# A change to a kernel

A Trainium2 kernel in raw Bass. Each change is traced through the code before it is run; then its result is given, and at the end why.

## The inputs

From the reference program:

~~~python
D_MODEL = 1024
BATCH = 1
SEQ = 512
DEPTH = 1
RET_HEADS = 4
RET_QK_DIM = 128
RET_V_DIM = 256
RET_CHUNK = 128
RET_QK_WIDTH = RET_HEADS * RET_QK_DIM
RET_V_WIDTH = RET_HEADS * RET_V_DIM
ROPE_BASE = 10000.0
SGU_GROUPS = 4
SGU_GROUP_DIM = 256
SGU_CHUNK = 128
SGU_WIDTH = SGU_GROUPS * SGU_GROUP_DIM
IN_WIDTHS = (RET_QK_WIDTH, RET_QK_WIDTH, RET_V_WIDTH, RET_V_WIDTH, SGU_WIDTH, SGU_WIDTH, D_MODEL, D_MODEL)
IN_WIDTH = 7168
IN_SPLITS = (512, 1024, 2048, 3072, 4096, 5120, 6144)
PEER_HEADS = 8
PEER_N_KEYS = 128
PEER_N_EXPERTS = PEER_N_KEYS * PEER_N_KEYS
PEER_KEY_DIM = 256
PEER_HALF = PEER_KEY_DIM // 2
PEER_TOPK = 16
PEER_TOKEN_BLOCK = 128
N_MOD = 6
EPS = 1e-6
_first_inputs = first_inputs
_narrow_inputs = first_inputs
DEPTH_2 = 2
CTX_LEN = 256
GRID_W = 64
BLOCK = 128
WINDOW = 128
NEG_INF = -1e30
H_A = 8
HKV_A = 2
G_A = H_A // HKV_A
HD_A = 64
SCALE_A = HD_A ** -0.5
H_B = 8
Q_LORA = 384
KV_LORA = 256
NOPE_B = 64
ROPE_B = 32
V_B = 64
W_C = 512
def setup_inputs(seed=0):
    out = dict(first_inputs(seed))
    for name, value in second_inputs(seed + 1).items():
        if name != "x":
            out[name + "_2"] = value
    return out
def setup_inputs(seed=0):
    import zlib
    import numpy as np
    out = dict(_drawn_inputs(seed))
    spreads = {}
    factors = {'c_2': 2.751,
     'ctx_2': 42.282,
     'c_ctx_2': 41.87,
     'b_mod_2': 8.0,
     'g_pre_2': 8.0,
     'g_post_2': 8.0,
     'sink_2': 8.0,
     'g_qa_2': 64.0,
     'w_qb_2': 37.139,
     'g_kva_2': 64.0,
     'w_kvb_2': 36.604,
     'conv_w_2': 2.753}
    for name, (base, spread) in spreads.items():
        noise = np.random.default_rng([zlib.crc32(name.encode()), seed]).standard_normal(out[name].shape)
        drawn = base * np.exp(spread * noise) if base else spread * noise
        out[name] = jnp.asarray(drawn.astype(out[name].dtype))
    for name, factor in factors.items():
        out[name] = (out[name] * factor).astype(out[name].dtype)
    return out
~~~

## The kernel

This version passes the check below. Parts that the changes do not touch are left out, as marked.

~~~python
import numpy as np
import concourse.bass as bass
from concourse import mybir
from contextlib import ExitStack
P = 128
D = 1024
T = 512
C = 256
A = T + C
KD = D // P
TX, TA = T // P, A // P
EPS = 1e-6
RET_H, RET_DK, RET_DV = 4, 128, 256
PH, PK, NK = 8, 16, 128
NEG = -3.0e38
MASKED = -1e30
LAYERS = 2
HA, HDA, HB, NOPE, ROPE, VB = 8, 64, 8, 64, 32, 64
QKB = NOPE + ROPE
QL, KVL = 3, 2
IN_SIZES = (512, 128, 128, 512, 384, 256, 32, 512, 512, 512, 512, 512, 1024, 1024, 1024)
IN_NAMES = ("qa", "ka", "va", "za", "qlb", "kvlb", "krb", "zb", "bc", "cc", "uc", "zc", "ga", "gb", "gc")
IN_AT = dict(zip(IN_NAMES, np.concatenate([[0], np.cumsum(IN_SIZES)[:-1]]).tolist()))
QN_AT = 2
RING = 8
QUAD, QUADS = 32, 4
# ... lines 27 to 70 left out
CONSTS = [("ident", 128), ("perm128", 128), ("permA", 128), ("iota128", 128)]
# ... lines 72 to 81 left out
    def chunk(self, key, what, split=True):
        n = len(self.chunks)
        self.chunk_at[key] = n
        self.chunks.append(what)
        self.free.append(None)
        if split:
            self.split_at[key] = self.split_of[n] = len(self.splits)
            self.splits.append(n)
    def mod(self, count=1):
        for _ in range(min(count, MODS - len(self.mods))):
            self.mods.append(len(self.chunks))
            self.chunk(("mod", len(self.mods) - 1), ("mod", len(self.mods) - 1), False)
    def job(self, key, owner, frees=()):
        j = Job()
        j.key, j.owner, j.fill, j.rank = key, owner, len(self.jobs), self.ranks[owner]
        j.bank = j.fill % RING
        j.before = self.jobs[j.fill - RING] if j.fill >= RING else None
# ... lines 99 to 107 left out
def units(kind, l):
    out = []
    for heads in ([(h, h + 4) for h in range(4)] if kind == "A" else [(h,) for h in range(HB)]):
        for qb in range(TX):
            lo, hi = (max(qb - 1, 0), min(qb + 2, TX)) if kind == "A" else (0, TX)
            out += [(h, qb, lo, hi) for h in heads]
# ... lines 114 to 124 stand in the diff
        for f in range(n):
            p.chunk((key, f), (*what, f))
            for c in cols:
                p.job((key, f, c), owner, [(key, f)] if c == cols[-1] else [])
# ... lines 129 to 167 left out
    for name, at in (("g_ret", 2048), ("u", 3072)):
# ... lines 169 to 178 left out
    for gate, at, name in (("gate_a", 5120, "ret_out"), ("gate_b", 6144, "sgu_out")):
# ... lines 180 to 216 left out
    for l in range(LAYERS):
        upd = l < LAYERS - 1
        xc = ("x", "c") if upd else ("x",)
# ... lines 220 to 223 left out
        def queries_a():
            for i in range(6):
                if i < 5:
# ... lines 227 to 230 left out
                    if both:
# ... lines 232 to 258 stand in the diff
            if h + 1 < HB:
# ... lines 260 to 262 left out
        def project(h):
# ... lines 264 to 266 left out
                p.job(("hq", l, h, "c"), "A", [] if h % 2 == 0 else [("hb", l, h)])
# ... lines 268 to 275 stand in the diff
                        p.job(("yt", b, l, f, c), "V")
# ... lines 277 to 291 left out
        def queries_b():
# ... lines 293 to 308 left out
            for t in range(TA):
                p.job(("vb", l, t), "A", [("vb", l)] if t == TA - 1 else [])
                if t == 0:
                    p.job(("qn", l), "A")
# ... lines 313 to 322 stand in the diff
                p.chunk((name, l, f), ("in2", l, IN_AT[name], f))
                for c in xc:
# ... lines 325 to 340 left out
    def inc(self, sem):
        self.made[sem.name] = self.made.get(sem.name, 0) + 1
        self.last = sem
        return 1
    def own(self):
        return self.last, self.at(self.last, self.made[self.last.name])
    def next(self, sem, n=1):
        self.taken[sem.name] = self.taken.get(sem.name, 0) + n
        return self.at(sem, self.taken[sem.name])
    def filling(self, filled, key):
        return self.at(filled, self.plan.by_key[key].fill + 1)
    def reading(self, sem, key):
        return self.at(sem, self.plan.by_key[key].rank + 1)
# ... lines 354 to 358 left out
def build(nc, plan, d, out):
# ... lines 360 to 367 left out
    with ctx:
        def sb(name, shape, dt=f32):
            return ctx.enter_context(nc.sbuf_tensor(name, shape, dt))
        vec = sb("vec", [P, NVEC])
        consts = {n: sb(n, [P, w]) for n, w in CONSTS}
# ... lines 373 to 381 left out
        rt = sb("rt", [P, A])
# ... lines 383 to 391 stand in the diff
        rs = sb("rs", [P, TX])
        warm = sb("warm", [P, 5])
# ... lines 394 to 396 left out
        def place(name, at, *dims, dt=f32):
            assert at + int(np.prod(dims)) <= POOL, name
            return nc.alloc_sbuf_tensor_at(name, [P, *dims], dt, offset=pool0 + 4 * at)
# ... lines 400 to 402 left out
        bank = [ctx.enter_context(nc.psum_tensor(f"bank{b}", [P, 512], f32)) for b in range(RING)]
        def sem(name):
            return ctx.enter_context(nc.semaphore(name))
        filled = sem("filled")
        act_read, dve_read = sem("act_read"), sem("dve_read")
        act_step, dve_step = sem("act_step"), sem("dve_step")
# ... lines 409 to 445 left out
        qk_ready, kx_ready = sem("qk_ready"), sem("kx_ready")
        kr_ready = sem("kr_ready")
# ... lines 448 to 453 stand in the diff
            return vec[:, VEC[name] + k:VEC[name] + k + n]
        def col(t, tt):
            return t[:, tt * P:(tt + 1) * P]
# ... lines 457 to 504 left out
        B0 = X0 + 12288
# ... lines 506 to 509 left out
        SrowB, PTB = place("SrowB", B0 + 6144, 3, A), place("PTB", B0 + 8448, 2, TA, P)
        QH, KH = place("QH", B0 + 9984, 2, A), place("KH", B0 + 11520, 2, A)
        KH2 = place("KH2", B0 + 19200, 2, A)
# ... lines 513 to 519 stand in the diff
        yT = place("yT", B0, 4, A)
        y2h, y2l = place("y2h", B0 + 3072, 4, A, dt=f32r), place("y2l", B0 + 6144, 4, A, dt=f32r)
# ... lines 522 to 525 left out
        OS = place("OS", B0 + 6144, KD, A)
        cosA, sinA, cosB, sinB = (tab[:, k * T:(k + 1) * T] for k in range(4))
# ... lines 528 to 542 stand in the diff
        def _(sp):
# ... lines 544 to 648 left out
        def _(pe):
# ... lines 650 to 669 left out
            def product(key, out_cols, pairs, rows=P, tiles=None, per=1):
                def calls(b):
                    for n, (a, r) in enumerate(pairs):
                        if tiles is not None and n % per == 0:
                            pe.wait_ge(tiles, k.next(tiles))
                        yield nc.tensor.matmul(b[0:rows, out_cols], a, r, start=n == 0, stop=n == len(pairs) - 1)
                fill(key, calls)
            def linear(key, chunk, src, cols, rows=P, tiles=None):
                wh, wl = halves(chunk)
                pairs = []
                for j in range(KD):
                    pairs += three((wh[:, j, 0:rows], wl[:, j, 0:rows]), [h[:, j, cols] for h in src])
                product(key, slice(0, cols.stop - cols.start), pairs, rows, tiles, 3)
# ... lines 683 to 712 left out
                def calls(b):
                    for j in range(n):
                        pe.wait_ge(sq_ready, k.next(sq_ready))
                        for g in range(QUADS):
                            yield nc.tensor.matmul(b[QUAD * g:QUAD * (g + 1), 0:q], ones[:, 0:QUAD],
                                                   src(j)[:, g * q:(g + 1) * q], start=j == 0, stop=j == n - 1)
# ... lines 719 to 740 left out
                    def calls(b, h=h, e=e):
                        for jt in range(TX):
                            yield nc.tensor.matmul(
                                b[:, jt * P:T], Vr[:, jt, h * RET_DV + e * P:h * RET_DV + (e + 1) * P],
                                ST[:, h % 2, jt, jt * P:T], start=jt == 0, stop=jt == TX - 1)
# ... lines 746 to 776 left out
                def calls(b, f=f):
                    for n in range(TX):
                        yield nc.tensor.matmul(col(b, n), SV[:, n, f * P:(f + 1) * P], ws[:, f // 2, :],
                                               start=True, stop=True)
# ... lines 781 to 799 left out
                        def calls(b, half=half):
                            for j in range(4):
                                yield nc.tensor.transpose(col(b, j), col(XW[:, 4 * half + j, :], SPARSE),
                                                          consts["ident"][:, :])
# ... lines 804 to 806 left out
                    def calls(b, f=f - 1):
                        for t in range(TX):
                            yield nc.tensor.matmul(col(b, t), col(Q2[:, f % 2, :], t), sub[:, f, :],
                                                   start=True, stop=True)
# ... lines 811 to 816 left out
                def calls(b):
                    for t in range(4):
                        yield nc.tensor.matmul(col(b, t), hotB[:, n % HOTS, t, :], hotA[:, n % HOTS, t, :],
                                               start=True, stop=True)
# ... lines 821 to 823 left out
                def calls(b):
                    for n, src in enumerate((kk1, kk2, gg)):
                        yield nc.tensor.transpose(col(b, n), src.rearrange("p a b -> p (a b)"), consts["ident"][:, :])
# ... lines 827 to 850 left out
                nc.tensor.transpose(bank[sums[dd].bank][:, TN:T], acc[:, 0, dd * P:(dd + 1) * P], consts["ident"][:, :])\
# ... lines 852 to 879 left out
            for l in range(LAYERS):
# ... lines 881 to 887 left out
                def queries_a():
                    for i in range(6):
                        if i < 5:
                            f = KEY_FIRST[i]
                            linear(("qa", l, f, "x"), ("qa", l, f), H2, xcols("x"))
                            if upd or f == 4:
                                linear(("qa", l, f, "c"), ("qa", l, f), H2, xcols("c"))
                        if i:
# ... lines 896 to 909 stand in the diff
                    wk = w[:, QL * P:(QL + KVL) * P].rearrange("p (k n) -> p k n", k=KVL)
                    for c in xc:
                        rows_ = P if c == "x" else QKB
                        product(("hq", l, h, c), slice(0, T if c == "x" else C),
                                [(wq[:, j, 0:rows_], LAT[:, j, xcols(c)]) for j in range(QL)], rows_)
# ... lines 915 to 971 stand in the diff
                            def calls(bk, c=c, f=f):
                                for n_, t in enumerate(range(0, TX) if c == "x" else range(TX, TA)):
                                    yield nc.tensor.transpose(col(bk, n_), col(spread_at(f), t),
                                                              consts["ident"][:, :])
# ... lines 976 to 1010 left out
                for t in range(TA):
# ... lines 1012 to 1015 left out
# ... lines 1016 to 1025 stand in the diff
                        for c in xc:
                            linear((name, l, f, c), (name, l, f), H2, xcols(c))
                merge(2)
                for f in range(8):
                    for c in xc:
                        linear((("wo", l), f, c), (("wo", l), f), H2, xcols(c),
                               tiles=t_split if f == 0 and c == "x" else None)
# ... lines 1033 to 1042 left out
        def _(act):
# ... lines 1044 to 1067 left out
            def filled_at(key):
                ahead(key)
                return k.filling(filled, key)
            def dve_at(key):
                ahead(key)
                return k.reading(dve_read, key)
            def out_of(key, dst, src_cols, func=ACT.Copy, rows=P, **kw):
                act.wait_ge(filled, filled_at(key))
                j = plan.by_key[key]
                assert j.owner == "A" and k.made.get(act_read.name, 0) == j.rank, key
                src = src_cols(bank[j.bank]) if callable(src_cols) else bank[j.bank][0:rows, src_cols]
                act.activation(dst, src, func, **kw).then_inc(act_read, k.inc(act_read))
# ... lines 1080 to 1257 left out
            for l in range(LAYERS):
# ... lines 1259 to 1279 left out
                def queries_a():
                    for i, f in enumerate(KEY_FIRST):
                        if i >= 3:
                            act.wait_ge(dve_read, dve_at(("qap", l, KEY_FIRST[i - 3])))
                        dst = qA[:, f, :] if f < 4 else kA[:, 0, :]
# ... lines 1285 to 1294 stand in the diff
                        old = max(n for n, u in enumerate(us) if u[0] == h - 2)
                        act.wait_ge(filled, filled_at(("S", "B", l, old, 1)))
# ... lines 1297 to 1300 left out
                    for c in ("x", "c") if h % 2 == 0 else ():
                        n_ = T if c == "x" else C
                        act.wait_ge(filled, filled_at(("hk", l, h, c)))
                        act.activation(keys_of(h + 1)[0:NOPE, xcols(c)],
                                       bank[plan.by_key[("hk", l, h, c)].bank][NOPE:2 * NOPE, 0:n_], ACT.Copy)\
                            .then_inc(act_step, k.inc(act_step))
# ... lines 1307 to 1317 stand in the diff
                                project(us[s][0] + 1)
                        if 2 <= s <= n + 1:
                            u = s - 2
# ... lines 1321 to 1348 stand in the diff
                    merge(b)
                def merge(b):
                    for f in range(8):
                        if f >= 2:
                            act.wait_ge(dve_read, dve_at(("br", b, l, f - 2, xc[-1])))
# ... lines 1354 to 1380 left out
                for t in range(TA):
                    out_of(("vb", l, t), vB[:, t, :], slice(0, 512))
                    if t == 0:
# ... lines 1384 to 1393 stand in the diff
                        if f >= 2:
# ... lines 1395 to 1426 left out
        def _(dve):
# ... lines 1428 to 1469 left out
            def act_at(key):
                ahead(key)
                return k.reading(act_read, key)
            def bank_of(key):
                ahead(key)
                dve.wait_ge(filled, k.filling(filled, key))
                j = plan.by_key[key]
                assert j.owner == "V" and k.made.get(dve_read.name, 0) == j.rank, key
                return bank[j.bank]
            def low_tile(dst, src, hi):
                dve.wait_ge(t_hi, k.next(t_hi))
                v.tensor_tensor(dst, src, hi.bitcast(f32), ALU.subtract).then_inc(t_split, k.inc(t_split))
# ... lines 1482 to 1485 left out
            dve.wait_ge(*k.own())
# ... lines 1487 to 1492 stand in the diff
                    m, bias = mod[:, lo:hi, 0], V("bias", lo, hi - lo)
                else:
                    m, bias = mod[:, lo:hi, 1:3], V("bias", lo, hi - lo).unsqueeze(2).to_broadcast([P, hi - lo, 2])
                v.tensor_tensor(m, m, bias, ALU.add).then_inc(dve_step, k.inc(dve_step))
                dve.wait_ge(*k.own())
            def inverted(key, r_, w):
                dve.wait_ge(act_read, act_at(key))
                v.reciprocal(r_[:, 0:w // QUADS], r_[:, 0:w // QUADS]).then_inc(norm_ready, k.inc(norm_ready))
# ... lines 1501 to 1897 left out
            for l in range(LAYERS):
# ... lines 1899 to 1908 left out
                def queries_a():
                    for i, f in enumerate(KEY_FIRST):
                        dst = qA[:, f, :] if f < 4 else kA[:, 0, :]
                        tmp = SG[:, i % 2, 0:T]
                        dve.wait_ge(act_read, act_at(("qa", l, f, "x")))
                        v.tensor_tensor(dst[:, 0:T], R4[:, i % 3, :], cosA, ALU.mult)\
                            .then_inc(dve_step, k.inc(dve_step))
                        v.tensor_tensor(tmp, bank_of(("qap", l, f))[:, :], sinA, ALU.mult)\
# ... lines 1917 to 1923 stand in the diff
                        us = units("B", l)
                        old = max(n for n, u in enumerate(us) if u[0] == h - 2)
                        dve.wait_ge(filled, k.filling(filled, ("S", "B", l, old, 1)))
# ... lines 1927 to 1932 left out
                    dve.wait_ge(kr_ready, k.next(kr_ready))
# ... lines 1934 to 1967 stand in the diff
# ... lines 1968 to 1975 left out
                        if s >= 3:
                            u = s - 3
# ... lines 1978 to 1991 stand in the diff
                                .then_inc(dve_step, k.inc(dve_step))
                            dve.wait_ge(*copied)
                            v.tensor_tensor(y_, b[r0:r0 + VB, 0:P], y_, ALU.add).then_inc(dve_read, k.inc(dve_read))
# ... lines 1995 to 2048 left out
                for j in range(QL):
# ... lines 2050 to 2059 stand in the diff
                    if f < 2:
# ... lines 2061 to 2063 left out
                    for c, z0, n_ in spans:
                        dve.wait_ge(act_read, act_at(("cc", l, f, c)))
                        v.tensor_tensor(z[:, z0:z0 + n_], bank_of(("uc", l, f, c))[:, 0:n_],
                                        C1[:, f % 2, xcols(c)], ALU.mult).then_inc(dve_read, k.inc(dve_read))
# ... lines 2068 to 2115 left out
    kind, rest = what[0], what[1:]
# ... lines 2117 to 2121 left out
    if kind in ("w_in", "w_ret_out", "w_sgu_out", "w_out", "peer_w_q"):
        at = rest[0] + rest[1] * P
        return tiles_of(a[kind][0][:, at:at + P])
    if kind == "in2":
        at = rest[1] + (rest[2] * P if len(rest) > 2 else 0)
# ... lines 2127 to 2166 left out
def swap(n, half, at=0):
# ... lines 2168 to 2175 left out
    consts = np.concatenate([np.eye(P, dtype=f), swap(P, 64), swap(P, 32),
                             np.tile(np.arange(P, dtype=f), (P, 1))], axis=1)
    pos = np.arange(T, dtype=f)
    inv = (f(10000.0) ** (-np.arange(64, dtype=f) * f(2.0) / f(128))).astype(f)
# ... lines 2180 to 2186 left out
        row, c = np.repeat(np.arange(T // 64, dtype=f), 64), np.tile(np.arange(64, dtype=f), T // 64)
# ... lines 2188 to 2196 left out
    band = np.where(np.abs(j - (i + P)) <= P, 0.0, MASKED).astype(f)
# ... lines 2198 to 2206 left out
    for n, row in plan.row_of.items():
# ... lines 2208 to 2214 left out
    consts, tab1, tab2 = shape_constants()
# ... lines 2216 to 2235 left out
~~~

## The check

Each version is built for the chip and then run in the instruction-level simulator with its race detector on. The run must end, and the outputs must be finite and agree with the reference within bounds. A version can fail by a data race, a semaphore race, a deadlock, NaN or inf, wrong values, a read of memory that it has not written, or a refusal by the build. The simulator fills memory that was never written with NaN and refuses most reads of bytes that still belong to an earlier tile.

## Change 1, to the kernel above

~~~diff
--- before.py
+++ after.py
@@ -114,11 +114,8 @@
         if l == 0:
             out += [(h, TX + c, 0, 0) for c in range(C // P) for h in heads]
     return out
-def scores_at(kind, us, s):
-    if s >= len(us) or (kind == "A" and s % 2):
-        return []
-    new = (s, s + 1) if kind == "A" else (s,)
-    return [(u, part) for part in (range(2) if us[s][3] > us[s][2] else (1,)) for u in new]
+def scores_of(us, *new):
+    return [(u, part) for part in (range(2) if us[new[0]][3] > us[new[0]][2] else (1,)) for u in new]
 def make_plan():
     p = Plan()
     def lin(key, what, owner, n, cols=("x",)):
@@ -232,27 +229,48 @@
                         p.job(("qa", l, f, "c"), "A", [("qa", l, f)])
                 if i:
                     p.job(("qap", l, KEY_FIRST[i - 1]), "V")
+        def values_a():
             p.chunk(("va", l), ("in2", l, IN_AT["va"]))
             p.job(("va", l, "x"), "A")
             p.job(("va", l, "c"), "A", [("va", l)])
-            for c in ("x", "c"):
-                p.job(("vat", l, c), "A")
-        def attend(kind):
-            us = units(kind, l)
+        def rows_out(kind, us, u):
+            _, _, lo, hi = us[u]
+            p.job(("T", kind, l, u, 0), "A")
+            if hi - lo + 2 > 4:
+                p.job(("T", kind, l, u, 1), "A")
+        def attend_a():
+            us = units("A", l)
+            n = len(us) // 2
+            for i in range(n + 2):
+                for u, part in scores_of(us, 2 * i, 2 * i + 1) if i < n else ():
+                    p.job(("S", "A", l, u, part), "V")
+                if i == 1:
+                    values_a()
+                if i == n + 1:
+                    z_gate(0, 1)
+                if i >= 2:
+                    p.job(("Y", "A", l, i - 2), "V")
+                if i == n:
+                    z_gate(0, 0)
+                if 1 <= i <= n:
+                    for u in (2 * i - 2, 2 * i - 1):
+                        rows_out("A", us, u)
+                if i == 1:
+                    for c in ("x", "c"):
+                        p.job(("vat", l, c), "A")
+        def attend_b():
+            us = units("B", l)
             n = len(us)
             for s in range(n + 3):
                 if s < n:
-                    if kind == "B" and us[s][1] == 0:
+                    if us[s][1] == 0:
                         heads(us[s][0])
-                for u, part in scores_at(kind, us, s):
-                    p.job(("S", kind, l, u, part), "V")
+                    for u, part in scores_of(us, s):
+                        p.job(("S", "B", l, u, part), "V")
                 if 2 <= s <= n + 1:
-                    _, _, lo, hi = us[s - 2]
-                    p.job(("T", kind, l, s - 2, 0), "A")
-                    if hi - lo + 2 > 4:
-                        p.job(("T", kind, l, s - 2, 1), "A")
+                    rows_out("B", us, s - 2)
                 if s >= 3:
-                    p.job(("Y", kind, l, s - 3), "V")
+                    p.job(("Y", "B", l, s - 3), "V")
         def heads(h):
             if h == 0:
                 project(0)
@@ -268,8 +286,13 @@
             if h % 2 == 0:
                 p.job(("hk", l, h, "x"), "A")
                 p.job(("hk", l, h, "c"), "A", [("hb", l, h)])
+        def z_gate(b, f):
+            p.chunk((("z", b, l), f), ("za", l, f) if b == 0 else ("in2", l, IN_AT["zb"], f))
+            for c in xc:
+                p.job((("z", b, l), f, c), "A", [(("z", b, l), f)] if c == xc[-1] else [])
         def branch(b):
-            lin(("z", b, l), ("za", l) if b == 0 else ("in2", l, IN_AT["zb"]), "A", 4, xc)
+            for f in range(2 if b == 0 else 0, 4):
+                z_gate(b, f)
             if b < 2:
                 for f in range(4):
                     for c in xc:
@@ -313,10 +336,10 @@
                 if t == QN_AT:
                     spreads(("qn", l))
         queries_b()
-        attend("B")
+        attend_b()
         branch(1)
         queries_a()
-        attend("A")
+        attend_a()
         branch(0)
         for f in range(4):
             for name, owner in (("cc", "A"), ("uc", "V"), ("bc", "V"), ("zc", "A")):
@@ -383,9 +406,9 @@
         rk = sb("rk", [P, A])
         cond = nc.alloc_sbuf_tensor_at("cond", [P, D], f32, offset=rt0 + 4 * T)
         tab = sb("tab", [P, 4096])
+        nsink = sb("nsink", [P, 16])
         mx = sb("mx", [P, 8, 2])
         nm = sb("nm", [P, 8])
-        es = sb("es", [P, 8])
         sm = sb("sm", [P, 8])
         inv = sb("inv", [P, TA, 8])
         mv = sb("mv", [P, TX, 2])
@@ -448,6 +471,7 @@
         row_ready, p_ready = sem("row_ready"), sem("p_ready")
         lat_ready = sem("lat_ready")
         c_ready = sem("c_ready")
+        sink_in, sink_ready = sem("sink_in"), sem("sink_ready")
         os_ready, os_summed = sem("os_ready"), sem("os_summed")
         block = ctx.enter_context(nc.Block())
         def V(name, k=0, n=1):
@@ -513,7 +537,10 @@
         vB = place("vB", B0 + 13056, TA, 512)
         YT = place("YT", B0 + 16128, 4, A)
         qA, kA = place("qA", B0 + 1536, 4, A), place("kA", B0 + 4608, 1, A)
-        SrowA, PTA = place("SrowA", B0 + 5376, 3, A), place("PTA", B0 + 7680, 2, TA, P)
+        SrowA = place("SrowA", B0 + 5376, 3, A)
+        PTA = [place("PTA0", B0, 2, TX + 1, P), place("PTA1", B0 + 7680, 2, TX + 1, P)]
+        nmA, smA, esA = (place(n_, B0 + 20736 + 48 * i_, TA, HA) for i_, n_ in enumerate(("nmA", "smA", "esA")))
+        mxA = place("mxA", B0 + 20880, 8)
         M4 = place("M4", B0 + 9216, KD, A)
         vA = place("vA", B0 + 15360, TA, P)
         vT = place("vT", B0 + 7680, 1, A)
@@ -528,15 +555,12 @@
         band = tab[:, 4 * T:4 * T + 3 * P]
         Srow = {n_: [t_[:, r, :] for r in range(3)] + [tab[:, 2560:2560 + A]]
                 for n_, t_ in (("A", SrowA), ("B", SrowB))}
-        PT = {"A": PTA, "B": PTB}
         def lat_sq(j):
             return SrowB[:, j, :] if j < 3 else PTB[:, :, :, :].rearrange("p a b c -> p a (b c)")[:, j - 3, :]
         def spread_at(f):
             return (SG, SG2)[f // 2][:, f % 2, :]
         def keys_of(h):
             return (KH, KH2)[h % 4 // 2][:, h % 2, :]
-        def place_of(kind, h):
-            return (h % 4, h // 4) if kind == "A" else (h // 2, h % 2)
         def xcols(c):
             return slice(0, T) if c == "x" else slice(T, A)
         @block.sync
@@ -896,14 +920,62 @@
                             f = KEY_FIRST[i - 1]
                             pe.wait_ge(act_read, k.reading(act_read, ("qa", l, f, "x")))
                             product(("qap", l, f), slice(0, T), [(consts["permA"][:, :], R4[:, (i - 1) % 3, :])])
+                def values_a():
                     for c in ("x", "c"):
                         linear(("va", l, c), ("va", l), H2, xcols(c))
+                def values_out():
                     pe.wait_ge(act_read, k.reading(act_read, ("va", l, "c")))
                     for c, tiles in (("x", range(0, TX)), ("c", range(TX, TA))):
                         def calls(b, tiles=tiles):
                             for n, t in enumerate(tiles):
                                 yield nc.tensor.transpose(col(b, n), col(vT[:, 0, :], t), consts["ident"][:, :])
                         fill(("vat", l, c), calls)
+                def rows_out(kind, us, u):
+                    tiles = us[u][3] - us[u][2] + 2
+                    pe.wait_ge(p_ready, k.next(p_ready))
+                    for part in range(2):
+                        t0, t1 = 4 * part, min(tiles, 4 * part + 4)
+                        if t1 > t0:
+                            def calls(b, t0=t0, t1=t1):
+                                for t in range(t0, t1):
+                                    yield nc.tensor.transpose(col(b, t - t0), col(Srow[kind][u % 4], t),
+                                                              consts["ident"][:, :])
+                            fill(("T", kind, l, u, part), calls)
+                def attend_a():
+                    us = units("A", l)
+                    n = len(us) // 2
+                    for i in range(n + 2):
+                        if i < n and us[2 * i][1] == 0:
+                            pe.wait_ge(qk_ready, k.next(qk_ready, 1 if i else 2))
+                        for u, part in scores_of(us, 2 * i, 2 * i + 1) if i < n else ():
+                            h, qb, lo, hi = us[u]
+                            p0 = HDA * (h // 4)
+                            q, kk = col(qA[p0:p0 + HDA, h % 4, :], qb), kA[p0:p0 + HDA, 0, :]
+                            keys = kk[:, T:A] if part else kk[:, lo * P:hi * P]
+                            product(("S", "A", l, u, part), slice(0, C if part else (hi - lo) * P), [(q, keys)])
+                        if i == 1:
+                            values_a()
+                        if i == n + 1:
+                            z_gate(0, 1)
+                        if i >= 2:
+                            j = i - 2
+                            lo, hi = us[2 * j][2:]
+                            tiles = list(range(lo, hi)) + [TX, TX + 1]
+                            pe.wait_ge(act_read, k.reading(act_read, ("T", "A", l, 2 * j + 1, 1 if len(tiles) > 4 else 0)))
+                            def calls(b, j=j, tiles=tiles):
+                                for n_, t in enumerate(tiles):
+                                    for s in range(2):
+                                        r_ = slice(HDA * s, HDA * (s + 1))
+                                        yield nc.tensor.matmul(b[r_, 0:P], vA[:, t, r_], PTA[j % 2][:, s, n_, :],
+                                                               start=n_ == 0, stop=n_ == len(tiles) - 1)
+                            fill(("Y", "A", l, j), calls)
+                        if i == n:
+                            z_gate(0, 0)
+                        if 1 <= i <= n:
+                            for u in (2 * i - 2, 2 * i - 1):
+                                rows_out("A", us, u)
+                        if i == 1:
+                            values_out()
                 def project(h):
                     w = whole(("hb", l, h))
                     wq = w[:, 0:QL * P].rearrange("p (k n) -> p k n", k=QL)
@@ -915,57 +987,42 @@
                     for c in ("x", "c") if h % 2 == 0 else ():
                         product(("hk", l, h, c), slice(0, T if c == "x" else C),
                                 [(wk[:, j, :], LAT[:, QL + j, xcols(c)]) for j in range(KVL)])
-                def attend(kind):
-                    us = units(kind, l)
+                def attend_b():
+                    us = units("B", l)
                     n = len(us)
                     for s in range(n + 3):
-                        if kind == "A" and s < n and us[s][1] == 0 and us[s][0] < 4:
-                            pe.wait_ge(qk_ready, k.next(qk_ready, 1 if s else 2))
-                        if kind == "B" and s < n and us[s][1] == 0:
+                        if s < n and us[s][1] == 0:
                             h = us[s][0]
                             if h == 0:
                                 project(0)
                             if h + 1 < HB:
                                 project(h + 1)
                             pe.wait_ge(qk_ready, k.next(qk_ready))
-                        for u, part in scores_at(kind, us, s):
+                        for u, part in scores_of(us, s) if s < n else ():
                             h, qb, lo, hi = us[u]
-                            if kind == "A":
-                                p0 = HDA * (h // 4)
-                                q, kk = col(qA[p0:p0 + HDA, h % 4, :], qb), kA[p0:p0 + HDA, 0, :]
-                            else:
-                                q, kk = col(QH[0:QKB, h % 2, :], qb), keys_of(h)[0:QKB, :]
+                            q, kk = col(QH[0:QKB, h % 2, :], qb), keys_of(h)[0:QKB, :]
                             keys = kk[:, T:A] if part else kk[:, lo * P:hi * P]
-                            product(("S", kind, l, u, part), slice(0, C if part else (hi - lo) * P), [(q, keys)])
+                            product(("S", "B", l, u, part), slice(0, C if part else (hi - lo) * P), [(q, keys)])
                         if 2 <= s <= n + 1:
-                            u = s - 2
-                            _, _, lo, hi = us[u]
-                            tiles = hi - lo + 2
-                            pe.wait_ge(p_ready, k.next(p_ready))
-                            for part in range(2):
-                                t0, t1 = 4 * part, min(tiles, 4 * part + 4)
-                                if t1 > t0:
-                                    def calls(b, t0=t0, t1=t1, u=u):
-                                        for t in range(t0, t1):
-                                            yield nc.tensor.transpose(col(b, t - t0), col(Srow[kind][u % 4], t),
-                                                                      consts["ident"][:, :])
-                                    fill(("T", kind, l, u, part), calls)
+                            rows_out("B", us, s - 2)
                         if s >= 3:
                             u = s - 3
                             h, qb, lo, hi = us[u]
                             tiles = list(range(lo, hi)) + [TX, TX + 1]
-                            pe.wait_ge(act_read, k.reading(act_read, ("T", kind, l, u, 1 if len(tiles) > 4 else 0)))
-                            v_ = vA[:, :, HDA * (h // 4):] if kind == "A" else vB[:, :, VB * h:]
+                            pe.wait_ge(act_read, k.reading(act_read, ("T", "B", l, u, 1 if len(tiles) > 4 else 0)))
+                            v_ = vB[:, :, VB * h:]
                             def calls(b, u=u, v_=v_, tiles=tiles):
                                 for n_, t in enumerate(tiles):
                                     p0 = VB * (n_ % 2)
-                                    yield nc.tensor.matmul(b[p0:p0 + VB, 0:P], v_[:, t, 0:VB], PT[kind][:, u % 2, n_, :],
+                                    yield nc.tensor.matmul(b[p0:p0 + VB, 0:P], v_[:, t, 0:VB], PTB[:, u % 2, n_, :],
                                                            start=n_ < 2, stop=n_ >= len(tiles) - 2)
-                            fill(("Y", kind, l, u), calls)
+                            fill(("Y", "B", l, u), calls)
+                def z_gate(b, f):
+                    for c in xc:
+                        linear((("z", b, l), f, c), (("z", b, l), f), H2, xcols(c))
                 def branch(b):
-                    for f in range(4):
-                        for c in xc:
-                            linear((("z", b, l), f, c), (("z", b, l), f), H2, xcols(c))
+                    for f in range(2 if b == 0 else 0, 4):
+                        z_gate(b, f)
                     for f in range(4):
                         pe.wait_ge(inv_ready, k.next(inv_ready))
                         for c in xc:
@@ -1016,10 +1073,10 @@
                     if t == QN_AT:
                         spread_norm(("qn", l), rt, A if upd else T)
                 pe.wait_ge(lat_ready, k.next(lat_ready, QL))
-                attend("B")
+                attend_b()
                 branch(1)
                 queries_a()
-                attend("A")
+                attend_a()
                 branch(0)
                 for f in range(4):
                     for name in ("cc", "uc", "bc", "zc"):
@@ -1285,10 +1342,43 @@
                         out_of(("qa", l, f, "x"), R4[:, i % 3, :], slice(0, T))
                         if upd or f == 4:
                             out_of(("qa", l, f, "c"), dst[:, T:A], slice(0, C))
-                    for c in ("x", "c"):
-                        out_of(("va", l, c), vT[:, 0, xcols(c)], slice(0, T if c == "x" else C))
-                    out_of(("vat", l, "x"), vA[:, 0:TX, :], lambda b: b[:, :].rearrange("p (t n) -> p t n", t=TX))
-                    out_of(("vat", l, "c"), vA[:, TX:TA, :], lambda b: b[:, 0:C].rearrange("p (t n) -> p t n", t=2))
+                def attend_a():
+                    us = units("A", l)
+                    n = len(us) // 2
+                    for i in range(n + 2):
+                        for s in range(2):
+                            if i < n:
+                                u = 2 * i + s
+                                h, qb, lo, hi = us[u]
+                                row = Srow["A"][u % 4][:, 0:(hi - lo) * P + C]
+                                act.wait_ge(dve_read, dve_at(("S", "A", l, u, 1)))
+                                act.activation(row, row, ACT.Exp, scale=-1.0, bias=nmA[:, qb, h:h + 1],
+                                               accum_out=smA[:, qb, h:h + 1]).then_inc(p_ready, k.inc(p_ready))
+                            if i == 1 and s == 0:
+                                for c in ("x", "c"):
+                                    out_of(("va", l, c), vT[:, 0, xcols(c)], slice(0, T if c == "x" else C))
+                            if i == n and s == 0:
+                                z_gate(0, 0)
+                            if 1 <= i <= n:
+                                u = 2 * i - 2 + s
+                                tiles = us[u][3] - us[u][2] + 2
+                                if i >= 3:
+                                    act.wait_ge(filled, filled_at(("Y", "A", l, i - 3)))
+                                for part in range(2):
+                                    t0, t1 = 4 * part, min(tiles, 4 * part + 4)
+                                    if t1 > t0:
+                                        out_of(("T", "A", l, u, part),
+                                               PTA[(i - 1) % 2][:, s, t0:t1, :].rearrange("p a b -> p (a b)"),
+                                               slice(0, (t1 - t0) * P))
+                        if i == 1:
+                            out_of(("vat", l, "x"), vA[:, 0:TX, :], lambda b: b[:, :].rearrange("p (t n) -> p t n", t=TX))
+                            out_of(("vat", l, "c"), vA[:, TX:TA, :], lambda b: b[:, 0:C].rearrange("p (t n) -> p t n", t=2))
+                        if i == n:
+                            act.wait_ge(sink_in, k.next(sink_in))
+                            act.activation(esA[:, 0:w // P, :], esA[:, 0:w // P, :], ACT.Exp)\
+                                .then_inc(sink_ready, k.inc(sink_ready))
+                        if i == n + 1:
+                            z_gate(0, 1)
                 def project(h):
                     if h >= 2:
                         us = units("B", l)
@@ -1307,11 +1397,11 @@
                         act.wait_ge(*k.own())
                         out_of(("hk", l, h, c), keys_of(h)[0:NOPE, xcols(c)], slice(0, n_), rows=NOPE)
                     act.activation(keys_of(h)[NOPE:QKB, :], KR[NOPE:QKB, 0, :], ACT.Copy).then_inc(kr_ready, k.inc(kr_ready))
-                def attend(kind):
-                    us = units(kind, l)
+                def attend_b():
+                    us = units("B", l)
                     n = len(us)
                     for s in range(n + 3):
-                        if s < n and kind == "B" and us[s][1] == 0:
+                        if s < n and us[s][1] == 0:
                             if us[s][0] == 0:
                                 project(0)
                             if us[s][0] + 1 < HB:
@@ -1321,28 +1411,27 @@
                             _, _, lo, hi = us[u]
                             tiles = hi - lo + 2
                             if u >= 2:
-                                act.wait_ge(filled, filled_at(("Y", kind, l, u - 2)))
+                                act.wait_ge(filled, filled_at(("Y", "B", l, u - 2)))
                             for part in range(2):
                                 t0, t1 = 4 * part, min(tiles, 4 * part + 4)
                                 if t1 > t0:
-                                    out_of(("T", kind, l, u, part),
-                                           PT[kind][:, u % 2, t0:t1, :].rearrange("p a b -> p (a b)"),
+                                    out_of(("T", "B", l, u, part),
+                                           PTB[:, u % 2, t0:t1, :].rearrange("p a b -> p (a b)"),
                                            slice(0, (t1 - t0) * P))
                         if s < n:
                             h, qb, lo, hi = us[s]
                             W = (hi - lo) * P + C
                             m = s % 8
                             act.wait_ge(row_ready, k.next(row_ready))
-                            if kind == "A":
-                                act.activation(es[:, m:m + 1], V("sink", l * 8 + h), ACT.Exp, bias=nm[:, m:m + 1])\
-                                    .then_inc(act_step, k.inc(act_step))
-                            row = Srow[kind][s % 4][:, 0:W]
+                            row = Srow["B"][s % 4][:, 0:W]
                             act.activation(row, row, ACT.Exp, bias=nm[:, m:m + 1], accum_out=sm[:, m:m + 1])\
                                 .then_inc(p_ready, k.inc(p_ready))
+                def z_gate(b, f):
+                    for c in xc:
+                        out_of((("z", b, l), f, c), yT[:, f, xcols(c)], slice(0, T if c == "x" else C), ACT.Silu)
                 def branch(b):
-                    for f in range(4):
-                        for c in xc:
-                            out_of((("z", b, l), f, c), yT[:, f, xcols(c)], slice(0, T if c == "x" else C), ACT.Silu)
+                    for f in range(2 if b == 0 else 0, 4):
+                        z_gate(b, f)
                     for f in range(4):
                         act.wait_ge(dve_read, dve_at(("yt", b, l, f, xc[-1])))
                         high_tile(y2h[:, f, 0:w], yT[:, f, 0:w])
@@ -1384,10 +1473,10 @@
                         root(("qn", l), rt, w, QL * P)
                     if t == QN_AT:
                         spread_norm(("qn", l), rt, w)
-                attend("B")
+                attend_b()
                 branch(1)
                 queries_a()
-                attend("A")
+                attend_a()
                 branch(0)
                 for f in range(5):
                     if f < 4:
@@ -1487,6 +1576,7 @@
             for n, g in ((0, 3), (1, 2), (1, 3)):
                 v.memset(epsx[QUAD * g:QUAD * (g + 1), n:n + 1], QUAD * QUAD * EPS).then_inc(dve_step, k.inc(dve_step))
             dve.wait_ge(vec_loaded, 16)
+            v.tensor_scalar(nsink[:, :], V("sink", 0, 16), -1.0, None, ALU.mult).then_inc(dve_step, k.inc(dve_step))
             def biased(lo, hi):
                 dve.wait_ge(mod_used, hi)
                 if lo < MODS1:
@@ -1917,7 +2007,45 @@
                             .then_inc(dve_read, k.inc(dve_read))
                         dve.wait_ge(*k.own())
                         v.tensor_tensor(dst[:, 0:T], dst[:, 0:T], tmp, ALU.add).then_inc(qk_ready, k.inc(qk_ready))
-                    dve.wait_ge(act_read, act_at(("vat", l, "c")))
+                def attend_a():
+                    us = units("A", l)
+                    n = len(us) // 2
+                    for i in range(n + 2):
+                        if 2 <= i < n:
+                            u = 2 * i - 3
+                            dve.wait_ge(filled, k.filling(filled, ("T", "A", l, u, 1 if us[u][3] - us[u][2] > 2 else 0)))
+                        for u, part in scores_of(us, 2 * i, 2 * i + 1) if i < n else ():
+                            h, qb, lo, hi = us[u]
+                            nl = (hi - lo) * P
+                            at, n_ = (nl, C) if part else (0, nl)
+                            b = bank_of(("S", "A", l, u, part))
+                            m0 = (lo - qb + 1) * P
+                            add = band[:, P:P + 1].to_broadcast([P, n_]) if part else band[:, m0:m0 + nl]
+                            least = nsink[:, l * 8 + h:l * 8 + h + 1]
+                            if part and nl:
+                                dve.wait_ge(dve_read, k.reading(dve_read, ("S", "A", l, u, 0)))
+                                least = mxA[:, u % 8:u % 8 + 1]
+                            v.tensor_tensor_reduce(Srow["A"][u % 4][:, at:at + n_], b[:, 0:n_], add, -HDA ** -0.5, least,
+                                                   ALU.add, ALU.min,
+                                                   nmA[:, qb, h:h + 1] if part else mxA[:, u % 8:u % 8 + 1])\
+                                .then_inc(dve_read, k.inc(dve_read))
+                        if i == n - 1:
+                            dve.wait_ge(*k.own())
+                            v.tensor_tensor(esA[:, 0:w // P, :], nmA[:, 0:w // P, :],
+                                            V("sink", l * 8, 8).unsqueeze(1).to_broadcast([P, w // P, 8]), ALU.add)\
+                                .then_inc(sink_in, k.inc(sink_in))
+                        if i >= 2:
+                            h, qb, _, _ = us[2 * (i - 2)]
+                            v.tensor_copy(YT[:, h, qb * P:(qb + 1) * P], bank_of(("Y", "A", l, i - 2))[:, 0:P])\
+                                .then_inc(dve_read, k.inc(dve_read))
+                    dve.wait_ge(p_ready, k.next(p_ready, 2 * n))
+                    dve.wait_ge(sink_ready, k.next(sink_ready))
+                    v.tensor_tensor(smA[:, 0:w // P, :], smA[:, 0:w // P, :], esA[:, 0:w // P, :], ALU.add)\
+                        .then_inc(dve_step, k.inc(dve_step))
+                    dve.wait_ge(*k.own())
+                    v.reciprocal(inv[:, 0:w // P, :].rearrange("p q (f s) -> p q s f", s=2),
+                                 smA[:, 0:w // P, :].rearrange("p q (s f) -> p q s f", s=2))\
+                        .then_inc(dve_step, k.inc(dve_step))
                 def project(h):
                     b = bank_of(("hq", l, h, "x"))
                     if h >= 2:
@@ -1934,34 +2062,28 @@
                     q_ = QH[NOPE:QKB, h % 2, 0:T]
                     v.tensor_tensor(q_, q_, t_[NOPE:QKB, 0:T], ALU.add)\
                         .then_inc(qk_ready, k.inc(qk_ready))
-                def attend(kind):
-                    us = units(kind, l)
+                def attend_b():
+                    us = units("B", l)
                     n = len(us)
-                    scale = HDA ** -0.5 if kind == "A" else QKB ** -0.5
                     for s in range(n + 3):
-                        if s < n and kind == "B" and us[s][1] == 0:
+                        if s < n and us[s][1] == 0:
                             if us[s][0] == 0:
                                 project(0)
                             if us[s][0] + 1 < HB:
                                 project(us[s][0] + 1)
-                        new = scores_at(kind, us, s)
+                        new = scores_of(us, s) if s < n else ()
                         if s >= 4 and new:
                             old = new[-1][0] - 4
                             lo4, hi4 = us[old][2:]
-                            dve.wait_ge(filled, k.filling(filled, ("T", kind, l, old, 1 if hi4 - lo4 > 2 else 0)))
+                            dve.wait_ge(filled, k.filling(filled, ("T", "B", l, old, 1 if hi4 - lo4 > 2 else 0)))
                         for u, part in new:
                             h, qb, lo, hi = us[u]
                             nl = (hi - lo) * P
-                            row, m = Srow[kind][u % 4], u % 8
-                            low_ = V("sink", l * 8 + h) if kind == "A" else NEG
+                            row, m = Srow["B"][u % 4], u % 8
                             at, n_ = (nl, C) if part else (0, nl)
-                            b = bank_of(("S", kind, l, u, part))
-                            if kind == "A" and part == 0:
-                                m0 = (lo - qb + 1) * P
-                                add = band[:, m0:m0 + nl]
-                            else:
-                                add = band[:, P:P + 1].to_broadcast([P, n_])
-                            v.tensor_tensor_reduce(row[:, at:at + n_], b[:, 0:n_], add, scale, low_, ALU.add,
+                            b = bank_of(("S", "B", l, u, part))
+                            add = band[:, P:P + 1].to_broadcast([P, n_])
+                            v.tensor_tensor_reduce(row[:, at:at + n_], b[:, 0:n_], add, QKB ** -0.5, NEG, ALU.add,
                                                    ALU.max, mx[:, m, part:part + 1])\
                                 .then_inc(dve_read, k.inc(dve_read))
                             if not part:
@@ -1978,14 +2100,10 @@
                             h, qb, lo, hi = us[u]
                             m = u % 8
                             dve.wait_ge(p_ready, k.next(p_ready))
-                            if kind == "A":
-                                v.tensor_tensor(sm[:, m:m + 1], sm[:, m:m + 1], es[:, m:m + 1], ALU.add)\
-                                    .then_inc(dve_step, k.inc(dve_step))
-                                dve.wait_ge(*k.own())
-                            f, half = place_of(kind, h)
+                            f, half = h // 2, h % 2
                             r0, o0 = half * VB, (1 - half) * VB
                             y_ = YT[r0:r0 + VB, f, qb * P:(qb + 1) * P]
-                            b = bank_of(("Y", kind, l, u))
+                            b = bank_of(("Y", "B", l, u))
                             v.tensor_copy(y_, b[o0:o0 + VB, 0:P]).then_inc(dve_step, k.inc(dve_step))
                             copied = k.own()
                             v.reciprocal(inv[:, qb, 2 * f + half:2 * f + half + 1], sm[:, m:m + 1])\
@@ -2050,10 +2168,10 @@
                     v1(LAT[:, j, 0:w], LAT[:, j, 0:w], V(f"qa{l}", j), rt[:, 0:w], ALU.mult, ALU.mult)\
                         .then_inc(lat_ready, k.inc(lat_ready))
                 dve.wait_ge(x_kept, k.at(x_kept, 16 * (l + 1)))
-                attend("B")
+                attend_b()
                 branch(1)
                 queries_a()
-                attend("A")
+                attend_a()
                 branch(0)
                 for f in range(4):
                     z, y = ZP[:, f % 2, :], yT[:, f, :]
~~~

### Trace

1. Hunks in order.
- `scores_of` replaces `scores_at`.
- The plan moves `va`, `vat` and two z gates into `attend_a`, and Y("A") becomes one job per pair.
- Allocation: `nsink` replaces `es`; semaphores `sink_in` and `sink_ready` are new; PTA splits into PTA0 (B0) and PTA1 (B0+7680); `nmA/smA/esA/mxA` start at B0+20736.
- PE: `values_a`, `values_out`, paired attention, `attend_b`, `z_gate`.
- ACT: Exp with scale -1 and nmA bias, `va`/`vat` evacuations moved, sink Exp.
- DVE: `nsink`, negated min reduction, one YT copy per pair, batched reciprocal. The wait on `act_at(("vat", l, "c"))` is removed.

2. Units. For l=0 each head pair has 4+2 query blocks, so n=24; for l=1, n=16. `us[2i]` is head h and `us[2i+1]` is head h+4. Pair 0 has qb=0, lo=0, hi=2, 4 tiles: one T job per unit. Pair 1 has hi-lo=3, and so has pair 2: 5 tiles, two T parts each.

3. Do owners read in plan order? A jobs at i=1: va x, va c, T(0), T(1), vat x, vat c. ACT issues va at s=0, then T(0), T(1), then vat after the s loop. At i=n, z(0,0) precedes the T jobs in both; z(0,1) follows at n+1. V jobs are S, then Y(i-2), in both. The rank assertions hold.

4. Memory. PTA0 is 2*5*128 = 1280 words, B0..B0+1280, below qA at B0+1536. yT rows 0 and 1 cover B0..B0+1536, over PTA0. At i=n ACT writes yT row 0; n is even, so pair n-2 used PTA0. PE issues Y(n-2) before z(0,0), and ACT waits on `filled` for z(0,0); matmuls complete in program order, as the Trainium skill's TensorE page says, so the read is over. Row 1 is safe likewise, since Y(n-1) reads PTA1. PTA1 covers vT (B0+7680); its first write is at ACT i=2, after ACT waited for both vat fills. The small arrays begin where KH2 ends (19200+1536=20736) and end at 20888; POOL and any other tenant there are left out.

5. Row slots. Pair i uses slots 2i%4 and (2i+1)%4, last used by pair i-2. DVE waits for the last T of u=2i-3: at i=2, u=1, part 0; at i=3, u=3, part 1 (3>2). PE fills those at its iteration i-1. PTA reuse: ACT at i=3 waits for Y(0) before pair 2 overwrites PTA0. Both close.

6. Arithmetic. DVE gives (S+add)*(-0.125), min with -sink, so nmA = -max; Exp(-row + nmA) is the right softmax numerator. esA = nmA + sink, then Exp. Masked entries become +1.25e29, never the minimum, and exponentiate to 0. Part 1 waits for part 0's `dve_read` before using mxA. The reciprocal maps smA (s f) to inv (f s), matching the old index 2f+half. YT takes head h in rows 0-63 and h+4 in rows 64-127, matching `r_`. Values hold.

7. Semaphores. DVE takes 2n of `p_ready` at the end, ACT gives 2n. qk_ready is 2 then 1 three times. sink_in has DVE alone as incrementer, sink_ready ACT alone. DVE reaches sink_in at n-1, before ACT needs it at n. Counts match.

8. Context query columns. The old PE wait on ("va",l,"c") stood before every score. Now the last earlier `act_read` wait is ("qa",l,3,"x"). kA's context columns come from f=4, first in KEY_FIRST, so they are covered. ("qa",l,3,"c") feeds only pairs from i=18 at l=0, long after PE's va and T waits. Covered.

9. Is vA written before Y reads it? ACT writes vA in `out_of(("vat", l, "x"), ...)` and `("vat", l, "c")` at the end of i=1. PE reads vA in Y(0) at i=2, after `pe.wait_ge(act_read, k.reading(act_read, ("T", "A", l, 2 * j + 1, ...)))`. For j=0 this is T(1) part 0. If its rank is r, the wait is r+1; vat x has rank r+1 and vat c r+2, needing r+2 and r+3. The wait does not cover them.

10. Could a bank wait cover them? Relative fills: S of pair 1 = 0..3, va = 4,5, T(0),T(1) = 6,7, vat = 8,9, S of pair 2 = 10..13, Y(0) = 14. With RING 8, fills 10..13 wait on jobs 2..5 and Y(0) on job 6. Bank reuse of vat's jobs 8 and 9 comes only at 16 and 17. At i=2, qb is 2, so no `qk_ready` wait; `p_ready` in rows_out comes after Y(0).

11. Could DVE carry the order? S of pair 2 on PE needs DVE only for jobs 2 and 3, and DVE no longer waits on vat: its wait was removed. The old code filled vat well before any Y, with DVE waiting on vat before the first score and PE waiting through `p_ready`. Nothing printed replaces it. The hidden part of `fill` would need a wait beyond bank reuse.

12. Progress. At i=2 DVE waits raw for T(1), with va's weight split between. Whether `ahead` has already issued that split is in left-out lines, so nothing is concluded. The ring needs otherwise point backwards: S(i) fills need only reads from iteration i-1.

13. Forecast. The certain fault is Y(0) reading vA with no order against ACT's two vat writes, in layer 0 already. The race detector should report it; a NaN or stale value would be only a consequence. The unseen `ahead` distance leaves a smaller chance of deadlock, and the pool limit a small chance of refusal.

Verdict before the run: it fails with a data race (chance of passing: 7 in 100).

### Result

The version failed with a data race.

~~~text
RaceCondition: Single-core race (core 0)
READ(vA_134) without proper synchronization with prior op WRITE(vA_134) which is Activation instruction #1751, but this READ is only synchronized with Activation instructions through #1750.
Prior Instruction I-27551 : ACT Activation wait:S[filled]>=770 out=[dt.float32@vA_134_set:[[768, 128], [1, 512]]] in=[dt.float32@bank1_set:[[512, 128], [1, 512]], 0, 1, 0] func=ActivationFunctionType.Copy  update:S[act_read]++1
Current Instruction I-16464 :  PE Matmult wait:S[act_read]>=507 out=[dt.float32@bank7_set:[[512, 64], [1, 128]]] in=[dt.float32@PTA0_127_set:[[1280, 128], [1, 128]], dt.float32@vA_134_set:[[768, 128], [1, 64]]] start_tensor_calc=True stop_tensor_calc=False tile_size=(128, 64) tile_position=(0, 0) 
~~~

## Trying a fix

Steps 9 to 11 found this fault. The prior write I-27551 is ACT's 512-column `vat` x copy, Activation #1751; PE's Y(0) matmul I-16464 is behind `act_read` waits that go only up to the count of T(1). `vat` c has the last rank, so waiting for it covers all three.

~~~diff
--- before.py
+++ after.py
@@ -962,5 +962,6 @@
                             lo, hi = us[2 * j][2:]
                             tiles = list(range(lo, hi)) + [TX, TX + 1]
-                            pe.wait_ge(act_read, k.reading(act_read, ("T", "A", l, 2 * j + 1, 1 if len(tiles) > 4 else 0)))
+                            last = ("T", "A", l, 2 * j + 1, 1 if len(tiles) > 4 else 0) if j else ("vat", l, "c")
+                            pe.wait_ge(act_read, k.reading(act_read, last))
                             def calls(b, j=j, tiles=tiles):
                                 for n_, t in enumerate(tiles):
~~~

Y(0) now waits for 510, past T(1) and both `vat` copies; later pairs wait for T counts that are higher still. ACT makes those copies at the end of i=1 from banks that PE fills in its own i=1, so no cycle arises. The failing run reached Y(0), so the raw DVE wait of step 12 did not stop it there. The remaining risk is a second race hidden behind this one, around the z gates, the sink or left-out `branch` lines. Chance of passing: 82 in 100.

The patched version passed the check.

The pass confirms the missing order: Y(0) now follows T(1) and both vat copies. The patch cures the fault and keeps the paired attention, the batched reciprocal and the z gates. It gives up only that the first matmuls of Y(0), which of the two vat copies need vat x alone, could start before vat c. No hunk was tested alone, and the patched version was not run on a chip. The printed code shows no second place to mend.

## Why change 1 failed

A wait on a counting semaphore covers an engine's writes only up to the rank waited for. In the passing kernel the same form of wait sufficed, because vat was evacuated before any T and so ranked below it. DVE's removed `act_at(("vat", l, "c"))` wait also stood before every score.

The rule comes from the code and the Trainium skill's overview: engines meet only through semaphores, and unsynchronised access to shared memory is a real hazard. A chip could therefore multiply stale `vA` (not run).

The trace in hindsight. The forecast was right, by the right cause. Step 9 decided it; step 10 ruled out bank reuse. Step 8's order of `KEY_FIRST` rests on left-out lines.

Step 12 is too narrow in "need only reads from iteration i-1": iteration 5 of layer 0 has only five jobs, so the first score fills of iteration 6 reuse banks from iteration 4. Those needs still point backwards.

The deadlock doubt of step 12 and the pool-limit doubt of steps 4 and 13 are settled for the simulator by the patched version, which passed with the same placement and one stronger wait.

To carry over. When evacuations that share one counting semaphore are reordered, recompute for each consumer, its first trip included, whether the rank it waits on is still at least the rank of every operand's writer, or whether another wait orders that writer before it.
